# A change to a kernel

A Trainium2 kernel in Tile. Each change is traced through the code before it is run; then its result is given, and at the end why.

## The inputs

From the reference program:

~~~python
D_MODEL = 1024
BATCH = 1
SEQ = 512
DEPTH = 2
CHUNK = 64
N_MIXERS = 2
HEAD_SIZE = 64
N_HEADS = D_MODEL // HEAD_SIZE
D_FF = 4 * D_MODEL
CONV_WIDTH = 3
D_DECAY_LORA = 64
D_AAA_LORA = 64
D_MV_LORA = 32
D_GATE_LORA = 160
N_CONV_LAYERS = (DEPTH + 1) // 2
N_RWKV_LAYERS = DEPTH // 2
N_VRES = max(N_RWKV_LAYERS - 1, 0)
N_MOD = 6
NORM_EPS = 1e-6
GN_EPS = 64e-5
N_A_LAYERS = DEPTH // 2
N_B_LAYERS = DEPTH - N_A_LAYERS
GDN_HEADS = 8
GDN_DK = 128
GDN_DV = 128
GDN_KDIM = GDN_HEADS * GDN_DK
GDN_VDIM = GDN_HEADS * GDN_DV
QKV_DIM = 2 * GDN_KDIM + GDN_VDIM
GDN_PROJ_DIM = QKV_DIM + GDN_VDIM + 2 * GDN_HEADS
CONV_WIDTH_2 = 4
SB_HEADS = 8
SB_DH = D_MODEL // SB_HEADS
SB_DIM = SB_HEADS * SB_DH
Q_BLOCK = 128
D_FF_2 = -(-8 * D_MODEL // (3 * 256)) * 256
EPS = 1e-6
_drawn_inputs = setup_inputs
def setup_inputs(seed=0):
    out = dict(first_inputs(seed))
    for name, value in second_inputs(seed + 1).items():
        if name != "x":
            out[name + "_2"] = value
    return out
def setup_inputs(seed=0):
    import zlib
    import numpy as np
    out = dict(_drawn_inputs(seed))
    spreads = {}
    factors = {'rw_w1': 8.0,
     'rw_w2': 8.0,
     'rw_a0': 7.363,
     'rw_a1': 7.137,
     'rw_a2': 7.176,
     'rw_k_k': 2.97,
     'rw_ln_w': 7.011,
     'rw_ln_b': 8.0,
     'attn_norm_2': 5.245,
     'ffn_norm_2': 5.213,
     'gdn_o_gain_2': 8.0,
     'kv_norm_2': 24.507,
     'k_gain_2': 24.186,
     'sb_q_gain_2': 23.656}
    for name, (base, spread) in spreads.items():
        noise = np.random.default_rng([zlib.crc32(name.encode()), seed]).standard_normal(out[name].shape)
        drawn = base * np.exp(spread * noise) if base else spread * noise
        out[name] = __import__('jax').numpy.asarray(drawn.astype(out[name].dtype))
    for name, factor in factors.items():
        out[name] = (out[name] * factor).astype(out[name].dtype)
    return out
~~~

## The kernel

This version passes the check below. Parts that the changes do not touch are left out, as marked.

~~~python
from contextlib import ExitStack
import numpy as np
import concourse.bass as bass
import concourse.tile as tile
from concourse import mybir
from concourse._compat import with_exitstack
F32 = mybir.dt.float32
F32R = mybir.dt.float32r
AF = mybir.ActivationFunctionType
ALU = mybir.AluOpType
P = 128
S = 512
D = 1024
KD = 8
# ... lines 15 to 88 left out
def layout(I):
    I = {k: np.asarray(v) for k, v in I.items()}
    A = {}
# ... lines 92 to 126 left out
    A["rkv"] = np.concatenate([_blocks(I["rw_w_rkv"][0, i]) for i in range(3)], axis=0)
    A["rwo"] = _blocks(I["rw_w_o"][0])
# ... lines 129 to 131 left out
    l2 = np.zeros((KD, P, 512), np.float32)
    for m in range(KD):
        sl = slice(m * P, (m + 1) * P)
        for q in range(2):
            l2[m, 64 * q:64 * q + 64, :P] = I["rw_w2"][0][:, sl]
            l2[m, 64 * q:64 * q + 64, P:2 * P] = I["rw_a2"][0][:, sl]
        l2[m, :, 2 * P:3 * P] = I["rw_g2"][0][:P, sl]
        for q in range(3):
            l2[m, 32 * q:32 * q + 32, 3 * P:] = I["rw_g2"][0][P:, sl]
    A["l2"] = l2
# ... lines 142 to 151 left out
    A["sout"] = _blocks(I["sb_w_out_2"][0])
    A["fgu"] = np.concatenate(
        [_blocks(_cols(I["ffn_w_gu_2"][i][:, :FF], I["ffn_w_gu_2"][i][:, FF:])) for i in range(2)], axis=0)
    dn = []
    for i in range(2):
        for (a, n) in FCH:
            dn.append(_blocks(I["ffn_w_down_2"][i][a * P:(a + n) * P]).reshape(-1))
    A["fdn"] = np.concatenate(dn)
    return {k: np.ascontiguousarray(v) for k, v in A.items()}
FCH = ((0, 8), (8, 8), (16, 6))
NRAW = 4
# ... lines 163 to 168 stand in the diff
    def __init__(self, ctx, tc, A, out):
        self.ctx, self.tc, self.nc, self.A, self.out = ctx, tc, tc.nc, A, out
        self.const = ctx.enter_context(tc.tile_pool(name="const", bufs=1))
        self.wp = ctx.enter_context(tc.tile_pool(name="wp", bufs=3))
        self.pp = ctx.enter_context(tc.tile_pool(name="pp", bufs=1, space=bass.MemoryType.PSUM))
        nc = self.nc
        self.cst = self.const.tile([P, NCST], F32, name="cst")
        self.vec = self.const.tile([P, NVEC], F32, name="vec")
        nc.sync.dma_start(self.vec, A["vec"])
        self.fill = {}
        for n, w, val in (("onesD", P, 1.0 / D), ("ones1", P, 1.0), ("ones128", P, 1.0 / 128), ("eps6", 1, 1e-6),
# ... lines 180 to 182 left out
        self.x = [self.const.tile([P, S], F32, name=f"x{k}") for k in range(KD)]
# ... lines 184 to 186 left out
        self.sqtag = "t0"
    def C(self, n):
        if n in self.fill:
            return self.fill[n][:, :]
        o, w = CST[n]
        return self.cst[:, o:o + w] if o < NCST else self.cstg[:, o - NCST:o - NCST + w]
    def V(self, n, k=None):
        o = VEC[n]
        return self.vec[:, o:o + KD] if k is None else self.vec[:, o + k:o + k + 1]
    def phase(self, name):
        st = ExitStack()
        self.tmp = st.enter_context(self.tc.tile_pool(name="t" + name, bufs=2))
        return st
    def t(self, pool, tag, shape=(P, S), dt=F32, bufs=None):
        if tag in ("c0", "c1", "c2"):
            bufs = 1
        return pool.tile(list(shape), dt, tag=tag, name=tag, bufs=bufs)
    def ps(self, tag):
        return self.pp.tile([P, S], F32, tag=tag, name=tag, bufs=PSB[tag])
    def psa(self, tag="pA"):
        return self.ps("pA")
    def psm(self):
        return self.ps("mm")
    def wstream(self, src, kt=KD):
        nc = self.nc
        for ap in src:
            raw = self.t(self.wp, "raw", (P, KD, P), F32, NRAW)
            rv = raw[:, :kt, :]
            nc.sync.dma_start(rv, ap.rearrange("p (k c) -> p k c", k=kt))
            yield self.wsplit(rv, kt)
    def wsplit(self, rv, kt=KD, n=P):
        hi = self.t(self.wp, "whi", (P, KD, P), F32R, NSPL)[:, :kt, :n]
        lo = self.t(self.wp, "wlo", (P, KD, P), F32R, NSPL)[:, :kt, :n]
        self.split(rv, hi, lo)
        return hi, lo
    def mm(self, w, ahi, alo, ps=None, kt=KD, start=True, stop=True, msz=P):
        nc = self.nc
        hi, lo = w
        if ps is None:
            ps = self.psm()
        o = ps[:msz, :]
        for k in range(kt):
            for j, (a, b) in enumerate(((hi, ahi), (hi, alo), (lo, ahi))):
                nc.tensor.matmul(o, a[:, k, :], b[k], start=start and k == 0 and j == 0,
                                 stop=stop and k == kt - 1 and j == 2)
        return ps
    def mm2(self, ws, ahi, alo):
        nc = self.nc
        w = [next(ws), next(ws)]
        ps = [self.psm(), self.psm()]
        for k in range(KD):
            for q in range(2):
                hi, lo = w[q]
# ... lines 240 to 242 left out
    def tiles(self, ws, n, ahi, alo):
        for p in self.mm2(ws, ahi, alo):
            yield p
        for _ in range(n - 2):
            yield self.mm(next(ws), ahi, alo)
    def pmul(self, out, a, b, op=ALU.mult):
        self.nc.gpsimd.tensor_tensor(out, a, b, op)
    def split(self, src, hi, lo):
        self.nc.scalar.copy(hi, src)
        self.nc.vector.tensor_tensor(lo, src, hi.bitcast(F32), ALU.subtract)
    def acts(self, pool, tag, n=KD, bufs=None):
        hi = [self.t(pool, f"{tag}h{k}", (P, S), F32R, bufs) for k in range(n)]
        lo = [self.t(pool, f"{tag}l{k}", (P, S), F32R, bufs) for k in range(n)]
        return [h[:, :] for h in hi], [l[:, :] for l in lo]
    def ada_setup(self):
# ... lines 258 to 262 left out
        self.mod = [[self.const.tile([P, KD], F32, name=f"mod{i}{j}") for j in range(6)] for i in range(2)]
    def ada_job(self, i, j, b):
        nc = self.nc
        acc = self.t(self.tmp, "adacc", (P, 256))
        for kk in range(2):
            raw = self.t(self.wp, "raw", (P, KD, P), F32, NRAW).rearrange("p (k q) c -> p k (q c)", q=2)
# ... lines 269 to 276 left out
        ps = self.psa("adaps")
# ... lines 278 to 282 left out
        for _ in range(n):
            if self.pending:
                self.ada_job(*self.pending.pop(0))
    def sumsq(self, k, first):
        nc = self.nc
        if first:
            self.ss = self.t(self.const, "ss")
            nc.scalar.activation(self.ss, self.x[k], AF.Square)
        else:
            sq = self.t(self.tmp, self.sqtag)
            nc.scalar.activation(sq, self.x[k], AF.Square)
            (nc.vector if k == KD - 1 else nc.gpsimd).tensor_tensor(self.ss, self.ss, sq, ALU.add)
    def rstd(self, ps, eps, out=None, scale=-0.5, tag="t1"):
        nc = self.nc
        l = self.t(self.tmp, tag)
        nc.scalar.activation(l, ps, AF.Ln, bias=self.C(eps))
        r = out if out is not None else self.t(self.tmp, "t2" if tag == "t1" else "c2")
        nc.scalar.activation(r, l, AF.Exp, scale=scale)
# ... lines 301 to 304 left out
        nc.scalar.activation(t, r, AF.Square, scale=float(np.sqrt(0.5)))
        nc.vector.scalar_tensor_tensor(t, ps, eps, t, ALU.add, ALU.mult)
        nc.vector.scalar_tensor_tensor(r, t, 1.5, r, ALU.subtract, ALU.mult, reverse0=True)
        return r
    def norm_rstd(self, out=None):
        ps = self.psa("normps")
        self.nc.tensor.matmul(ps, self.C("onesD"), self.ss, start=True, stop=True)
        return self.rstd(ps, "eps6", out)
    def modulated(self, pool, i, j, tag, keep=None):
        nc = self.nc
        r = self.norm_rstd()
        sh, sc = self.mod[i][3 * j], self.mod[i][3 * j + 1]
        G = self.t(self.tmp, "G", (P, KD))
        nc.vector.scalar_tensor_tensor(G, sc, 1.0, self.V(f"norm_g{i}{j}"), ALU.add, ALU.mult)
        hi, lo = (None, None) if keep is not None else self.acts(pool, tag)
# ... lines 320 to 327 left out
    def gained(self, pool, gain, tag):
        nc = self.nc
        hi, lo = self.acts(pool, tag)
# ... lines 331 to 334 left out
    def add_x(self, ps, m, gate=None, last=None):
# ... lines 336 to 342 left out
    def conv_mixer(self):
        nc, A = self.nc, self.A
        with self.phase("cv"), self.tc.tile_pool(name="cv", bufs=1) as pool:
            h = self.modulated(pool, 0, 0, "h")
            yh, yl = self.acts(pool, "y")
            ws = self.tiles(self.wstream([A["cin"][b] for b in range(24)]), 24, *h)
# ... lines 349 to 351 left out
            for pr in range(4):
                cs = []
# ... lines 354 to 377 left out
    def out_proj(self, name, yh, yl, gate=None):
        ws = self.tiles(self.wstream([self.A[name][b] for b in range(8)]), 8, yh, yl)
        for m in range(KD):
            self.add_x(next(ws), m, gate, True)
            self.jobs()
    def out_proj2(self, name, pool, tag, Y, gate=None):
# ... lines 384 to 391 left out
        raw = self.t(self.wp, "raw", (P, KD, P), F32, NRAW)
        self.nc.sync.dma_start(raw, src[:, :, n * P:].rearrange("b p c -> p b c"))
        hi, lo = self.wsplit(raw)
# ... lines 395 to 398 left out
    def mlp(self, i):
        nc, A = self.nc, self.A
        with self.phase("mlp"), self.tc.tile_pool(name="mlp", bufs=1) as pool:
            h = self.modulated(pool, i, 1, "h")
            def up(q):
                hh, hl = self.acts(pool, "g", bufs=2)
                ws = self.tiles(self.wstream([A["mw1"][i * 32 + q * 8 + b] for b in range(8)]), 8, *h)
# ... lines 406 to 415 left out
            def down(q, g):
                ws = self.wstream([A["mw2"][(i * 4 + q) * 8 + b] for b in range(8)])
                for m in range(KD):
                    ps = self.mm(next(ws), *g)
                    self.add_x(ps, m, self.mod[i][5], q == 3)
# ... lines 421 to 428 left out
    def table(self, after=None, name="natural_log_exp_and_others"):
# ... lines 430 to 434 left out
    def inv_scratch(self, dp, n, bufs=2):
        nc = self.nc
        sc = []
        z = self.t(self.wp, "raw", (P, KD, P), F32, NRAW).rearrange("p k c -> p (k c)")[:64, :65]
        nc.gpsimd.memset(z, 0.0)
        for i in range(bufs):
            d1 = dp.tile([n * 65 * 64], F32, name=f"ivd{i}")
            d2 = dp.tile([n * 65 * 64], F32, name=f"ive{i}")
            nc.sync.dma_start(d2[:].rearrange("(n p c) -> p n c", n=n, p=64), z[:, None, :].to_broadcast([64, n, 65]))
            sc.append((d1, d2))
        return sc
    def inv_blocks(self, pool, sc, L, n):
        nc = self.nc
        d1, d2 = sc
        nb = 8 * n
        def diag(d):
            return d[:].rearrange("(u z) -> u z", z=1040)[:, 0:1024].rearrange("u (r k) -> u r k", k=64)[:, :, 0:16]
        def full(d, h):
            v = d[:].rearrange("(c z) -> c z", z=65 * 64)[:, 0:4096].rearrange("c (p k) -> p c k", k=64)
# ... lines 454 to 463 stand in the diff
        for j in range(15):
            k = 15 - j
            self.pmul(T16[:, :k, :j + 1], M[:, j, j + 1:][:, :, None].to_broadcast([nb, k, j + 1]),
                      X16[:, j, :j + 1][:, None, :].to_broadcast([nb, k, j + 1]))
            self.pmul(X16[:, j + 1:, :j + 1], X16[:, j + 1:, :j + 1], T16[:, :k, :j + 1], ALU.add)
            yield None
        nc.sync.dma_start(diag(d2), X16)
        X = self.t(pool, "ivX", (P, n, 64), bufs=2)
        for h in range(2):
            nc.sync.dma_start(X[HALF[h]], full(d2, h))
        yield X
    def inv64(self, pool, L, X, XF):
        nc = self.nc
        tt, mmul = nc.vector.tensor_tensor, nc.tensor.matmul
        n = X.shape[1]
        XT = self.t(pool, "ivXT", (P, n, 64))
        def f2(t):
            return t.rearrange("p n c -> p (n c)")
        def bank():
            return self.ps("pB")[:, 0:64 * n].rearrange("p (n c) -> p n c", n=n)
        nc.vector.transpose(f2(XT), f2(X))
        yield
        for b in (16, 32):
            pt = bank()
            for q in range(n):
                for h in range(2):
                    mmul(pt[HALF[h], q], L[h][:, q], X[HALF[h], q], start=True, stop=True)
            yield
            Tm = self.t(pool, "ivT", (P, n, 64))
            tt(Tm, pt, self.C(f"sv{b}")[:, None, :].to_broadcast([P, n, 64]), ALU.mult)
            yield
            p2 = bank()
            for q in range(n):
                for h in range(2):
                    mmul(p2[HALF[h], q], Tm[HALF[h], q], XT[HALF[h], q], start=True, stop=True)
            yield
            if b == 16:
                tt(XT, XT, p2, ALU.add)
# ... lines 502 to 505 left out
    def inv_dbl(self, pool, L1, LT, LB, n, XF):
        nc = self.nc
        tt = nc.vector.tensor_tensor
# ... lines 509 to 515 left out
        self.pmul(XT, L1, self.C("id64")[:, None, :].to_broadcast([P, n, 64]), ALU.add)
        flip(X, XT)
        b = 2
        while b <= 32:
            pt, p2 = halves(self.ps("pB"))
            msk = self.C(f"lv{b}").rearrange("p (h c) -> p h c", h=2)[:, None, :, :].to_broadcast([P, n, 2, 64])
            T = self.t(pool, "ivT", (P, n, 2, 64))
            for q in range(n):
                nc.tensor.matmul(pt[:, q], LB[:, q], X[:, q], start=True, stop=True)
            tt(T, pt[:, :, None, :].to_broadcast([P, n, 2, 64]), msk, ALU.mult)
            for q in range(n):
                nc.tensor.matmul(p2[:, q], T[:, q].rearrange("p h c -> p (h c)"), XT[:, q], start=True, stop=True)
            if b == 32:
                p1, pe = halves(self.ps("pB"))
                for q in range(n):
                    nc.tensor.matmul(p1[0:64, q], XT[0:64, q], T[0:64, q, 0, :], start=True, stop=True)
                tt(X[0:64], X[0:64], p1[0:64], ALU.add)
            if b < 32:
                tt(XT, XT, p2, ALU.add)
                flip(X, XT)
            else:
                for h in range(2):
                    pr = slice(64 * h, 64 * h + 64)
                    tt(XF[pr, :, pr], XT[pr], p2[pr], ALU.add)
            b *= 2
        for q in range(n):
            nc.tensor.matmul(p1[64:P, q], LT[0:64, q, 64:P], X[0:64, q], start=True, stop=True)
        nc.scalar.copy(X[64:P], p1[64:P])
        for q in range(n):
            nc.tensor.matmul(pe[0:64, q], X[64:P, q], XF[64:P, q, 64:P], start=True, stop=True)
        nc.scalar.copy(XF[0:64, :, 64:P], pe[0:64])
# ... lines 547 to 571 stand in the diff
        rr = self.norm_rstd()
        sh, scl = self.mod[1][0], self.mod[1][1]
        G = self.t(self.tmp, "G", (P, KD))
# ... lines 575 to 597 stand in the diff
                raw = self.t(self.wp, "raw", (P, KD, P), F32, NRAW)[:, :, :n]
                nc.sync.dma_start(raw, A["l1"][:, :, c0:c0 + n])
                w.append(self.wsplit(raw, KD, n))
                c0 += n
            for k in range(KD):
                hi, lo = (self.t(pool, "lx" + x, (P, S), F32R, 2) for x in "hl")
                mixk(j, k, hi, lo)
                for n, (wh, wl), o in zip(ns, w, ps):
                    for q, (a, b) in enumerate(((wh, hi), (wh, lo), (wl, hi))):
                        nc.tensor.matmul(o[:n, :], a[:, k, :], b, start=start and k == 0 and q == 0,
                                         stop=stop and k == KD - 1 and q == 2)
        def small(f, src):
            t = self.t(self.tmp, "t1")
            act(t[0:64, :], src, f)
            o = self.t(keep, f"t{f}", (P, S), F32R)
            nc.scalar.copy(o[0:64, :], t[0:64, :])
            tt(o[64:P, :], t[0:64, :], o[0:64, :].bitcast(F32), ALU.subtract)
            return o
        def kout(m, ps):
            nc.scalar.copy(K[m], ps)
            sq = self.t(self.tmp, "t0")
            act(sq, K[m], AF.Square, scale=self.V("k_k", m))
            pk = self.psa()
# ... lines 621 to 660 stand in the diff
        DEC = float(np.exp(-0.5))
        one65 = self.t(pool, "one65", (P, 8, 65))
        nc.gpsimd.memset(one65, 1.0)
        nc.gpsimd.memset(one65[:, :, 0:1], 0.0)
        omk = self.t(pool, "omk", (P, KD))
        ts(omk, self.V("k_a"), -1.0, 1.0, ALU.mult, ALU.add)
        def T(tag, shape=(P, S), bufs=1, dt=F32):
            return self.t(pool, tag, shape, dt, bufs)
        def v3(t):
# ... lines 670 to 683 stand in the diff
            for nm, T2, c0, o in (("w", Tw, 0, lw[:, :, 1:65]), ("a", Ta, P, a)):
                ps = self.ps("pB")
                mmul(ps, wh[:, c0:c0 + P], T2, start=True, stop=False)
                mmul(ps, wl[0:64, c0:c0 + P], T2[0:64, :], start=False, stop=True)
                e = T("e")
                ts(e, ps, self.V(nm + "0", m), -40.0, ALU.add, ALU.max)
                act(e, e, AF.Exp, scale=-1.0)
                act(e, e, AF.Ln, bias=self.C("one"))
                act(o, v3(e), AF.Exp, scale=-1.0)
            cs = T("cs", (P, 8, 65))
            nc.vector.tensor_tensor_scan(f2(cs), f2(one65), f2(lw), 0.0, ALU.mult, ALU.add)
            cm = T("cm", (P, 8, 65))
            self.pmul(cm, cs, cs[:, :, 32:33].to_broadcast([P, 8, 65]), ALU.subtract)
            ep, em = lw, cs[:, :, 0:64]
            act(ep, cm, AF.Exp, scale=-DEC)
            act(em, cm[:, :, 1:65], AF.Exp, scale=DEC)
            tt(fc[:, 0:7, m], cm[:, 0:7, 64], cm[:, 1:8, 0], ALU.subtract)
            nb = T("nb", (P, 8, 64))
            nc.scalar.copy(nb, nrm[:, m, :][:, :, None].to_broadcast([P, 8, 64]))
            pn = self.psa()
            for c in range(4):
                nc.tensor.transpose(pn[:, c * P:(c + 1) * P], f2(nb[:, 2 * c:2 * c + 2]), self.C("ident"))
            kk = nb
            stt(kk, v3(K[m]), self.V("k_k", m), v3(pn), ALU.mult, ALU.mult)
            k2 = T("k2", (P, 8, 64), 2)
            act(k2, a, AF.Identity, scale=self.V("k_a", m), bias=omk[:, m:m + 1])
            self.pmul(k2, k2, v3(K[m]))
            ar, kb = T("ar", (P, 8, 2, 64), 2), T("kb", (P, 8, 2, 64))
            stt(ar[:, :, 0, :], kk, -1.0, ep[:, :, 0:64], ALU.mult, ALU.mult)
            self.pmul(a, kk, a)
            tt(kb[:, :, 0, :], a, em, ALU.mult)
            self.pmul(kb[:, :, 1, :], k2, em)
            lo, hi = HALF
            nc.sync.dma_start(dr["kb"][hi, :, m], kb[hi])
            for i in range(2):
                nc.sync.dma_start(dr["kb"][lo, :, m, i], kb[lo, :, 1 - i])
            return ep, k2, ar
        def rest(m, ep, k2, ar):
            r = self.mm(next(wr), *mr)
            tt(ar[:, :, 1, :], v3(r), ep[:, :, 1:65], ALU.mult)
            nc.sync.dma_start(dr["ar"][:, :, m], ar)
            bo = T("bo")
# ... lines 726 to 767 stand in the diff
            return x.rearrange("p a t -> p (a t)")
        def heads(ms):
            return [(m, h, HALF[h], HALF[1 - h]) for m in ms for h in range(2)]
        def grp(g):
            return range(4 * g, 4 * g + 4), slice(4 * g, 4 * g + 4)
        def loads(c):
# ... lines 774 to 786 stand in the diff
            O = d["O"] = [T(f"O{h}", (P, KD, 2, 64), NB) for h in range(2)]
            for g in range(2):
                ms, sl = grp(g)
                pg = [self.psa(), self.psa()]
                for m, h, r, _ in heads(ms):
                    mmul(pg[h][:, (m % 4) * P:(m % 4 + 1) * P], f2(KB[r, m]), f2(AR[r, m]), start=True, stop=True)
                yield
                for h in range(2):
                    tt(O[h][:, sl].rearrange("p m a t -> p m (a t)"), pg[h].rearrange("p (m x) -> p m x", m=4),
                       self.C("ms")[:, None, :].to_broadcast([P, 4, P]), ALU.mult)
                yield
        def tokens(c):
            d = t[c]
            NN = d["NN"] = [T(f"NN{h}", bufs=2) for h in range(2)]
            pt = [hc(self.psa()) for _ in range(2)]
            for m, h, r, _ in heads(range(KD)):
                nc.tensor.transpose(pt[h][:, m], f2(d["KB"][r, m]), self.C("ident")[r, r])
            yield
            for h in range(2):
                nc.scalar.copy(NN[h], pt[h])
            yield
        def lts(c):
            O = t[c]["O"]
            return [O[1][HALF[0], :, 0, :], O[0][HALF[1], :, 0, :]]
        def blocks(c):
            for X in self.inv_blocks(pool, sc[c % 2], lts(c), KD):
                yield
            t[c]["X"] = X
        def inverse(c):
            XF = t[c]["XF"] = T("XF", bufs=2)
            yield from self.inv64(pool, lts(c), t[c]["X"], XF)
        def chain(c):
            d = t[c]
            AR, O, UV, NN, XF = d["AR"], d["O"], d["UV"], d["NN"], d["XF"]
            S0 = t["S"] if c else None
            p1, p2 = hc(self.psm()), hc(self.psm())
            rhs = T("rhs")
            Sn = T("S", bufs=2)
            for g in range(2):
                ms, sl = grp(g)
                for m in ms:
                    for _, h, r, w in heads([m]):
                        if c:
                            mmul(p1[w, m], AR[r, m, 0], S0[r, m], start=True, stop=False)
                    for _, h, r, w in heads([m]):
                        mmul(p1[w, m], O[h][r, m, 0], UV[h][r, m], start=c == 0, stop=True)
                yield
                nc.scalar.copy(rhs[:, sl], p1[:, sl])
            yield
            for g in range(2):
                ms, sl = grp(g)
                for m, h, r, w in heads(ms):
                    mmul(p2[w, m], XF[w, m], rhs[w, m], start=True, stop=True)
                yield
                nc.scalar.copy(UV[0][HALF[1], sl], p2[HALF[1], sl])
                nc.vector.tensor_copy(UV[1][HALF[0], sl], p2[HALF[0], sl])
            yield
            p3 = hc(self.psm())
            if c < 7:
                for g in range(2):
                    ms, sl = grp(g)
                    for m, h, r, w in heads(ms):
                        mmul(p3[r, m], NN[h][:, m], UV[h][:, m], start=True, stop=True)
                    yield
                    f = fc[:, c, sl][:, :, None].to_broadcast([P, 4, 64])
                    if c:
                        tt(Sn[:, sl], p3[:, sl], S0[:, sl], ALU.add)
# ... lines 854 to 856 left out
                yield
            py = d["y"] = hc(self.ps("pC"))
            for m in range(KD):
                for _, h, r, w in heads([m]):
                    mmul(py[r, m], UV[h][:, m], O[h][:, m, 1], start=True, stop=c == 0)
                for _, h, r, w in heads([m]):
                    if c:
                        mmul(py[r, m], S0[r, m], AR[r, m, 1], start=False, stop=True)
                if m == 3:
                    yield
            t["S"] = Sn
# ... lines 868 to 878 stand in the diff
            yc = self.t(self.tmp, "c0")
            tt(yc, py, rr, ALU.mult)
            yield
# ... lines 882 to 889 stand in the diff
            gens = list(gens)
            while gens:
                for g in list(gens):
                    if next(g, self) is self:
                        gens.remove(g)
# ... lines 895 to 916 stand in the diff
                                                                   space=bass.MemoryType.DRAM) as dp:
            self.cstg = self.t(pool, "cstg", (P, NCSTG - NCST))
            nc.sync.dma_start(self.cstg, A["cst"][:, NCST:])
            rb = self.t(pool, "rfin")
            self.norm_rstd(rb)
            fa = self.t(pool, "fa", (P, KD))
            nc.vector.tensor_tensor(fa, self.V("final_g"), self.V("attn_norm0"), ALU.mult)
            ah, al = self.gained(pool, lambda k: fa[:, k:k + 1], "a")
            for k in range(KD):
                nc.vector.scalar_tensor_tensor(self.x[k], self.x[k], self.V("final_g", k), rb, ALU.mult, ALU.mult)
                self.sumsq(k, k == 0)
            r12 = self.t(pool, "r12")
            self.norm_rstd(r12)
            nc.vector.tensor_tensor(r12, r12, rb, ALU.mult)
            w = self.t(pool, "gab", (P, KD, 16))
            nc.sync.dma_start(w, A["gab"])
            wh = self.t(pool, "gabh", (P, KD, 16), F32R)
            wl = self.t(pool, "gabl", (P, KD, 16), F32R)
            self.split(w[:, :, :], wh[:, :, :], wl[:, :, :])
            ps = self.mm((wh, wl), ah, al, msz=16)
            ab = self.t(pool, "ab", (16, S))
            nc.vector.tensor_tensor(ab, ps[:16, :], r12[:16, :], ALU.mult)
            pt = self.psa("gt")
            for c in range(4):
                nc.tensor.matmul(pt[:, c * 16:(c + 1) * 16], ab[:, c * P:(c + 1) * P], self.C("ident")[:16, :16],
                                 start=True, stop=True)
            nat = self.t(pool, "gnat", (P, 4, 16))
            nc.scalar.copy(nat, pt[:, :64].rearrange("p (c h) -> p c h", c=4))
# ... lines 945 to 950 left out
            nc.vector.tensor_tensor(z, nat[:, :, 8:16], hd[:, None, 8:16].to_broadcast([P, 4, 8]), ALU.add)
# ... lines 952 to 954 left out
            pt = self.psa("gt")
# ... lines 956 to 974 left out
            O = [self.t(pool, f"o{k}") for k in range(KD)]
            ws = self.wstream([A["gin"][b] for b in range(32)])
# ... lines 977 to 986 left out
    def softplus(self, out, z, pool, tag, shape, zlin=None):
# ... lines 988 to 990 left out
        nc.scalar.activation(e, e, AF.Exp, scale=-1.0)
# ... lines 992 to 998 left out
        nc.scalar.activation(e, e, AF.Exp, scale=-1.0)
        nc.scalar.activation(e, e, AF.Ln, bias=self.C("one")[:n])
        nc.scalar.activation(e, e, AF.Exp, scale=-1.0)
# ... lines 1002 to 1005 left out
    def gdn_head(self, pool, hd, ws, ah, al, r12, pads, rows, XT, beta, ngc, kdc, O):
        nc = self.nc
        tt, stt, ts = nc.vector.tensor_tensor, nc.vector.scalar_tensor_tensor, nc.vector.tensor_scalar
        def T(tag, shape=(P, S), bufs=1):
            return self.t(pool, tag, shape, F32, bufs)
        def v3(a):
            return a.rearrange("p (c t) -> p c t", c=4)
# ... lines 1013 to 1040 left out
        ps = self.mm(next(ws), ah, al)
# ... lines 1042 to 1045 left out
        kb = T("kb")
# ... lines 1047 to 1056 left out
        pk, pv = self.psa("pkt"), self.psa("pvt")
# ... lines 1058 to 1076 left out
        po = self.ps("pO")
# ... lines 1078 to 1080 left out
            pp = self.ps("pC")
# ... lines 1082 to 1107 left out
        pn = self.ps("pC")
# ... lines 1109 to 1112 left out
    def ffn(self, i, last=False):
        nc, A = self.nc, self.A
        with self.phase("ffn"), self.tc.tile_pool(name="ffn", bufs=1) as pool:
            rb = self.t(pool, "rb")
            ah, al = self.gained(pool, lambda k: self.V(f"ffn_norm{i}", k), "a")
            self.norm_rstd(rb)
            ws = self.tiles(self.wstream([A["fgu"][i * 44 + b] for b in range(44)]), 44, ah, al)
            def up(n):
                hh, hl = self.acts(pool, "g", bufs=2)
                for m in range(n):
                    pg, pu = next(ws), next(ws)
# ... lines 1124 to 1153 left out
    def sb(self):
        nc, A, tc = self.nc, self.A, self.tc
        with self.phase("sb"), tc.tile_pool(name="sb", bufs=1) as pool:
            kh, kl = self.gained(pool, lambda k: self.V("kv_norm", k), "kv")
            qh, ql = self.gained(pool, lambda k: self.V("attn_norm1", k), "qa")
            rb = self.t(pool, "rb")
# ... lines 1160 to 1165 left out
            O = [self.t(pool, f"o{k}") for k in range(KD)]
            ws = self.wstream([A["skvq"][b] for b in range(24)])
# ... lines 1168 to 1170 left out
    def sb_head(self, pool, h, ws, ka, qa, rb, qg, O):
        nc = self.nc
        tt, stt = nc.vector.tensor_tensor, nc.vector.scalar_tensor_tensor
        def T(tag, shape=(P, S), bufs=1):
            return self.t(pool, tag, shape, F32, bufs)
# ... lines 1176 to 1187 left out
        ps = self.mm(next(ws), *ka)
# ... lines 1189 to 1191 left out
        pv = self.psa("pv")
# ... lines 1193 to 1197 left out
        po = self.ps("pO")
# ... lines 1199 to 1201 left out
        for i in range(3, -1, -1):
            n = S - i * P
            sl = slice(i * P, S)
            pz = self.ps("pB")
# ... lines 1206 to 1211 left out
            sh, sl_ = (self.t(pool, "sph" + x, (P, S), F32R, 2) for x in "hl")
            self.split(sp[:, :n], sh[:, :n], sl_[:, :n])
            pc = self.ps("pC")
# ... lines 1215 to 1236 left out
    def run(self, phases=None):
        self.start = self.phase("st")
        nc = self.nc
        on = (lambda n: phases is None or n in phases)
        self.ada_setup()
        self.table(self.last_act)
        jord = (1, 0, 2, 3, 4, 5)
        order = [(i, j, b) for i in range(2) for j in jord for b in range(4)]
        self.pending = order
        for k in range(KD):
            self.sumsq(k, k == 0)
        if on("conv") or on("mlp0"):
            self.jobs(8)
            nc.sync.dma_start(self.cst, self.A["cst"][:, 0:NCST])
        else:
            self.pending = self.pending[24:] if on("rwkv") or on("mlp1") else []
            nc.sync.dma_start(self.cst, self.A["cst"][:, 0:NCST])
            self.jobs(24)
        if not on("conv"):
            if on("mlp0"):
                self.jobs(16)
            if on("rwkv"):
                self.jobs(24)
        self.start.close()
        if on("conv"):
            self.conv_mixer()
        if on("mlp0"):
            self.mlp(0)
        if on("rwkv"):
            self.rwkv()
        if on("mlp1"):
            self.mlp(1)
        if on("gdn"):
            self.gdn()
        if on("ffn0"):
            self.ffn(0, last=phases is not None and "ffn1" not in phases and "sb" not in phases)
        if on("sb"):
            self.sb()
        if on("ffn1"):
            self.ffn(1, True)
        elif not (phases is not None and phases[-1] == "ffn0"):
            for k in range(KD):
                self.nc.sync.dma_start(self.out[k], self.x[k])
# ... lines 1280 to 1297 left out
~~~

## The check

Each version is built for the chip and then run in the instruction-level simulator with its race detector on. The run must end, and the outputs must be finite and agree with the reference within bounds. A version can fail by a data race, a semaphore race, a deadlock, NaN or inf, wrong values, a read of memory that it has not written, or a refusal by the build. The simulator fills memory that was never written with NaN and refuses most reads of bytes that still belong to an earlier tile. Tile gives a tile its slot at its first write; tiles of one tag take their slots in the order in which the code first writes them, while other ready work may be reordered; a deadlock over slots is found when the kernel is built.

## Change 1, to the kernel above

~~~diff
--- before.py
+++ after.py
@@ -163,6 +163,8 @@
 NSPL = 2
 PSB = {"mm": 2, "pA": 2, "pB": 2, "pC": 1, "pO": 1}
 HALF = (slice(0, 64), slice(64, P))
+TH = S // 2
+TOK = (slice(0, TH), slice(TH, S))
 class Ctx:
     pass
 class Kern:
@@ -454,10 +456,10 @@
             return v[:, n * h:n * h + n]
         for h in range(2):
             nc.sync.dma_start(full(d1, h), L[h])
-        M = self.t(pool, "ivM", (nb, 16, 16), bufs=2)
+        M = self.t(pool, "ivM", (nb, 16, 16))
         nc.sync.dma_start(M, diag(d1))
         yield None
-        X16 = self.t(pool, "ivX16", (nb, 16, 16), bufs=2)
+        X16 = self.t(pool, "ivX16", (nb, 16, 16))
         T16 = self.t(pool, "ivT16", (nb, 16, 16))
         nc.gpsimd.memset(X16, 0.0)
         nc.gpsimd.memset(X16.rearrange("p i j -> p (i j)")[:, 0:256:17], 1.0)
@@ -547,25 +549,27 @@
     def rwkv(self):
         nc, A, tc = self.nc, self.A, self.tc
         with ExitStack() as outer:
+            def pool(name, st=None, side=None):
+                return (st or outer).enter_context(tc.tile_pool(name=name, bufs=1, side=side, reuse_waits="tile"))
             dp = outer.enter_context(tc.tile_pool(name="rd", bufs=1, space=bass.MemoryType.DRAM))
             dr = {n: dp.tile(sh, F32, name="s" + n) for n, sh in (
-                ("ar", [P, 8, KD, 2, 64]), ("kb", [P, 8, KD, 2, 64]), ("v", [4, P, 2, KD, 64]),
-                ("g1", [P, 8, KD, 64]), ("g2", [P, 8, KD, 64]))}
+                ("ar", [P, 8, KD, 2, 64]), ("kb", [P, 8, KD, 2, 64]))}
+            for n, sh in (("v", [2, P, 2, KD, 64]), ("g1", [P, 4, KD, 64]), ("g2", [P, 4, KD, 64])):
+                dr[n] = [dp.tile(sh, F32, name=f"s{n}{i}") for i in range(2)]
             sc = self.inv_scratch(dp, 16)
-            keep = outer.enter_context(tc.tile_pool(name="rk", bufs=1))
-            fc = self.t(keep, "fc", (P, 8, KD))
-            with tc.tile_pool(name="rm", bufs=1) as mix:
-                with self.phase("ra"), tc.tile_pool(name="ra", bufs=1) as pool:
-                    f = self.rwkv_first(mix, pool)
-                with self.phase("rf"), tc.tile_pool(name="rf", bufs=1) as pool:
+            fc = self.t(pool("rk"), "fc", (P, 8, KD))
+            half = [ExitStack() for _ in range(2)]
+            late = [pool(f"rv{i}", half[i], "right") for i in (1, 0)][::-1]
+            with ExitStack() as st:
+                mix = pool("rm", st)
+                with self.phase("ra"), ExitStack() as s2:
+                    f = self.rwkv_first(mix, pool("ra", s2), late)
+                with self.phase("rf"), ExitStack() as s2:
                     self.table(self.last_act)
-                    self.rwkv_factors(pool, dr, fc, *f)
-            yk = outer.enter_context(tc.tile_pool(name="ry", bufs=1))
-            Y = [self.t(yk, "y" + x, (P, KD, S), F32R) for x in "hl"]
-            with self.phase("rb"), tc.tile_pool(name="rb", bufs=1) as pool:
-                self.wkv(pool, dr, sc, fc, Y)
-                self.out_proj("rwo", *[[y[:, k, :] for k in range(KD)] for y in Y], self.mod[1][2])
-    def rwkv_first(self, keep, pool):
+                    self.rwkv_factors(pool("rf", s2), dr, fc, *f)
+            K, mv, Tg, Tg2 = f[0], f[3], *f[-2:]
+            self.wkv(pool, half, dr, sc, fc, K, mv, Tg, Tg2)
+    def rwkv_first(self, keep, pool, late):
         nc, A = self.nc, self.A
         tt, stt, ts = nc.vector.tensor_tensor, nc.vector.scalar_tensor_tensor, nc.vector.tensor_scalar
         act = nc.scalar.activation
@@ -575,23 +579,30 @@
         stt(G, scl, 1.0, self.V("norm_g10"), ALU.add, ALU.mult)
         h = [self.t(pool, f"hh{k}", (P, S + 1)) for k in range(KD)]
         xx = [self.t(pool, f"xx{k}") for k in range(KD)]
-        mv, mr = self.acts(keep, "mv"), self.acts(keep, "mr")
+        mr = self.acts(keep, "mr")
+        mv = [[[self.t(late[i], f"m{x}{k}", (P, TH), F32R) for k in range(KD)] for x in "hl"] for i in range(2)]
         nrm = self.t(keep, "nrm", (P, KD, 8))
-        K = [self.t(keep, f"k{m}") for m in range(KD)]
+        K = [self.t(late[1], f"k{m}") for m in range(KD)]
         def mixk(j, k, hi, lo):
             t = self.t(self.tmp, "t3")
             stt(t, xx[k], self.V(f"mu{j}", k), h[k][:, 1:], ALU.mult, ALU.add)
-            self.split(t, hi, lo)
-        def mix(j, mx):
-            for k in range(KD):
-                mixk(j, k, mx[0][k], mx[1][k])
+            nc.scalar.copy(hi, t)
+            (nc.gpsimd if k % 2 else nc.vector).tensor_tensor(lo, t, hi.bitcast(F32), ALU.subtract)
+        def mixv(j, k):
+            t = self.t(self.tmp, "t3")
+            stt(t, xx[k], self.V(f"mu{j}", k), h[k][:, 1:], ALU.mult, ALU.add)
+            for i in range(2):
+                nc.scalar.copy(mv[i][0][k], t[:, TOK[i]])
+            for i in range(2):
+                (nc.gpsimd if i else nc.vector).tensor_tensor(mv[i][1][k], t[:, TOK[i]], mv[i][0][k].bitcast(F32),
+                                                              ALU.subtract)
         for k in range(KD):
             nc.gpsimd.memset(h[k][:, 0:1], 0.0)
             xn = self.t(self.tmp, "t0")
             self.pmul(xn, self.x[k], rr)
             act(h[k][:, 1:], xn, AF.Identity, bias=sh[:, k:k + 1], scale=G[:, k:k + 1])
             (tt if k % 2 else nc.gpsimd.tensor_tensor)(xx[k], h[k][:, :S], h[k][:, 1:], ALU.subtract)
-            mixk(2, k, mv[0][k], mv[1][k])
+            mixv(2, k)
         def lora(j, c0, ns, ps, start=True, stop=True):
             w = []
             for n in ns:
@@ -621,40 +632,50 @@
             for c in range(4):
                 nc.tensor.matmul(pk[:, 2 * c:2 * c + 2], sq[:, c * P:(c + 1) * P], self.C("hsel"), start=True, stop=True)
             ts(nrm[:, m, :], pk[:, 0:8], 1e-24, None, ALU.max)
-        ws = self.tiles(self.wstream([A["rkv"][8 + b] for b in range(8)]), 8, *mv)
+        ws = self.wstream([A["rkv"][8 + b] for b in range(8)])
+        def ktile(m):
+            w = next(ws)
+            ps = self.psm()
+            for i in range(2):
+                self.mm(w, *mv[i], ps=ps[:, TOK[i]])
+            kout(m, ps)
         for m in range(2):
-            kout(m, next(ws))
+            ktile(m)
         pw = self.ps("pB")
         lora(1, 0, (P,), (pw,), stop=False)
-        kout(2, next(ws))
+        ktile(2)
         lora(4, P, (P,), (pw,), start=False)
-        kout(3, next(ws))
+        ktile(3)
         Tw, Ta = small(AF.Tanh, pw[0:64, :]), small(AF.Copy, pw[64:P, :])
         pg, pg2 = self.ps("pB"), self.ps("pC")
         lora(5, 2 * P, (P, 32), (pg, pg2))
-        kout(4, next(ws))
+        ktile(4)
         t = self.t(self.tmp, "t1")
         sig = [act(t, pg, AF.Sigmoid)]
-        Tg = [self.t(keep, "tg" + x, (P, S), F32R) for x in "hl"]
-        self.split(t[:, :], *[g[:, :] for g in Tg])
+        Tg = [[self.t(late[i], "tg" + x, (P, TH), F32R) for x in "hl"] for i in range(2)]
+        for i in range(2):
+            self.split(t[:, TOK[i]], *Tg[i])
         t = self.t(self.tmp, "t1")
         sig.append(act(t[0:32, :], pg2[0:32, :], AF.Sigmoid))
-        Tg2 = self.t(keep, "tg2", (P, S), F32R)
-        nc.scalar.copy(Tg2[0:32, :], t[0:32, :])
-        nc.scalar.copy(Tg2[64:96, :], t[0:32, :])
-        tt(Tg2[32:64, :], t[0:32, :], Tg2[0:32, :].bitcast(F32), ALU.subtract)
-        kout(5, next(ws))
-        mix(0, mr)
+        Tg2 = [self.t(late[i], "tg2", (P, TH), F32R) for i in range(2)]
+        for i in range(2):
+            nc.scalar.copy(Tg2[i][0:32, :], t[0:32, TOK[i]])
+            nc.scalar.copy(Tg2[i][64:96, :], t[0:32, TOK[i]])
+            tt(Tg2[i][32:64, :], t[0:32, TOK[i]], Tg2[i][0:32, :].bitcast(F32), ALU.subtract)
+        ktile(5)
+        for k in range(KD):
+            mixk(0, k, mr[0][k], mr[1][k])
         for m in range(6, 8):
-            kout(m, next(ws))
+            ktile(m)
         with ExitStack() as es:
             for i in sig:
                 es.enter_context(self.tc.issue_after(i.ins))
             self.last_act = act(nrm[:, :, :], nrm[:, :, :], AF.Sqrt)
         nc.vector.reciprocal(nrm[:, :, :], nrm[:, :, :])
-        mix(3, mv)
+        for k in range(KD):
+            mixv(3, k)
         return K, nrm, mr, mv, Tw, Ta, Tg, Tg2
-    def rwkv_factors(self, pool, dr, fc, K, nrm, mr, mv, Tw, Ta, Tg, Tg2):
+    def rwkv_factors(self, pool, dr, fc, K, nrm, mr, mv, Tw, Ta, *_):
         nc, A = self.nc, self.A
         tt, stt, ts = nc.vector.tensor_tensor, nc.vector.scalar_tensor_tensor, nc.vector.tensor_scalar
         act, mmul = nc.scalar.activation, nc.tensor.matmul
@@ -670,14 +691,8 @@
             return t.rearrange("p (c t) -> p c t", c=8)
         def f2(t):
             return t.rearrange("p c t -> p (c t)")
-        def w2(m, c0):
-            raw = self.t(self.wp, "raw", (P, KD, P), F32, NRAW).rearrange("p k c -> p (k c)")[:, :256]
-            nc.sync.dma_start(raw, A["l2"][m][:, c0:c0 + 256])
-            hl = [T(f"l2{x}", (P, 256), 2, F32R) for x in "hl"]
-            self.split(raw, *hl)
-            return hl
         def keys(m):
-            wh, wl = w2(m, 0)
+            wh, wl = self.narrow(pool, m, 0, 2)
             lw = T("lw", (P, 8, 65), 2)
             nc.gpsimd.memset(lw[:, :, 0:1], 0.0)
             a = T("a", (P, 8, 64))
@@ -726,42 +741,66 @@
             stt(v3(bo), v3(r), self.V("r_k", m), k2, ALU.mult, ALU.mult)
             pb = self.psa()
             mmul(pb, self.C("bd1"), bo, start=True, stop=True)
-            wh, wl = w2(m, 256)
-            pg = self.ps("pC")
-            for q, (a, b) in enumerate(((wh, Tg[0]), (wh, Tg[1]), (wl, Tg[0]))):
-                mmul(pg, a[:, 0:P], b, start=q == 0, stop=False)
-            nc.vector.tensor_copy(wh[64:96, P:], wl[64:96, P:].bitcast(F32))
-            mmul(pg, wh[0:96, P:], Tg2[0:96, :], start=False, stop=True)
-            g1 = T("g1")
-            act(g1, pg, AF.Copy, scale=self.V("ln_w", m))
-            nc.sync.dma_start(dr["g1"][:, :, m], v3(g1))
-            vps = self.mm(next(wv), *mv)
-            v = T("v")
-            nc.scalar.copy(v, vps)
-            g2 = T("g2")
-            tt(g2, pb, v, ALU.mult)
-            stt(g2, g2, self.V("ln_b", m), pg, ALU.add, ALU.mult)
-            nc.sync.dma_start(dr["g2"][:, :, m], v3(g2))
-            pt = self.ps("pO")
-            for q in range(4):
-                mmul(pt[:, q * P:(q + 1) * P], v[:, q * P:(q + 1) * P], self.C("bdc"), start=True, stop=True)
-            vt = T("vt")
-            nc.scalar.copy(vt, pt)
-            for q in range(4):
-                nc.sync.dma_start(dr["v"][q][:, :, m], vt[:, q * P:(q + 1) * P].rearrange("p (h f) -> p h f", h=2))
-        wr, wv = (self.wstream([A["rkv"][n * 8 + b] for b in range(8)]) for n in (0, 2))
+            nc.scalar.copy(K[m], pb)
+        wr = self.wstream([A["rkv"][b] for b in range(8)])
         nxt = keys(0)
         for m in range(KD):
             cur, nxt = nxt, keys(m + 1) if m < KD - 1 else None
             rest(m, *cur)
         act(fc[:, 0:7, :], fc[:, 0:7, :], AF.Exp, scale=-DEC)
-    def wkv(self, pool, dr, sc, fc, Y):
+    def narrow(self, pool, m, c0, bufs):
+        raw = self.t(self.wp, "raw", (P, KD, P), F32, NRAW).rearrange("p k c -> p (k c)")[:, :256]
+        self.nc.sync.dma_start(raw, self.A["l2"][m][:, c0:c0 + 256])
+        hl = [self.t(pool, f"l2{x}", (P, 256), F32R, bufs) for x in "hl"]
+        self.split(raw, *hl)
+        return hl
+    def values(self, pool, ws, i, m, dr, pb, mv, Tg, Tg2):
+        nc = self.nc
+        mmul = nc.tensor.matmul
+        w = next(ws)
+        wh, wl = self.narrow(pool, m, 256, 1)
+        nc.vector.tensor_copy(wh[64:96, P:], wl[64:96, P:].bitcast(F32))
+        yield
+        ps = self.ps("pB")
+        vps, pg = ps[:, :TH], ps[:, TH:]
+        for k in range(KD):
+            for j, (a, b) in enumerate(((0, 0), (0, 1), (1, 0))):
+                mmul(vps, w[a][:, k, :], mv[i][b][k], start=k == 0 and j == 0, stop=k == KD - 1 and j == 2)
+            yield
+        for q, (a, b) in enumerate(((wh[:, 0:P], Tg[i][0]), (wh[:, 0:P], Tg[i][1]), (wl[:, 0:P], Tg[i][0]),
+                                    (wh[0:96, P:], Tg2[i][0:96, :]))):
+            mmul(pg, a, b, start=q == 0, stop=q == 3)
+        yield
+        def T(tag, bufs=1):
+            return self.t(pool, tag, (P, TH), F32, bufs)
+        def v3(t):
+            return t.rearrange("p (c t) -> p c t", c=4)
+        v, g1, g2, vt = T("v", 2), T("g1"), T("g2"), T("vt")
+        nc.scalar.copy(v, vps)
+        nc.scalar.activation(g1, pg, AF.Copy, scale=self.V("ln_w", m))
+        nc.sync.dma_start(dr["g1"][i][:, :, m], v3(g1))
+        self.pmul(g2, pb[m][:, TOK[i]], v)
+        nc.vector.scalar_tensor_tensor(g2, g2, self.V("ln_b", m), pg, ALU.add, ALU.mult)
+        nc.sync.dma_start(dr["g2"][i][:, :, m], v3(g2))
+        pt = self.ps("pB")
+        for q in range(2):
+            mmul(pt[:, q * P:(q + 1) * P], v[:, q * P:(q + 1) * P], self.C("bdc"), start=True, stop=True)
+        yield
+        nc.scalar.copy(vt, pt[:, :TH])
+        for q in range(2):
+            nc.sync.dma_start(dr["v"][i][q][:, :, m], vt[:, q * P:(q + 1) * P].rearrange("p (h f) -> p h f", h=2))
+        yield
+    def wkv(self, mkpool, half, dr, sc, fc, pb, mv, Tg, Tg2):
         nc = self.nc
         tt = nc.vector.tensor_tensor
         mmul = nc.tensor.matmul
         t = {}
+        end = ExitStack()
+        pool = mkpool("rb", end)
+        pool2 = []
         def T(tag, shape=(P, KD, 64), bufs=1):
-            return self.t(pool, tag, shape, F32, bufs)
+            return self.t(pool2[0] if tag in ("UV0", "UV1", "g1", "g2", "NN0", "NN1", "rhs", "S") else pool,
+                          tag, shape, F32, bufs)
         def hc(ps):
             return ps.rearrange("p (m c) -> p m c", c=64)
         def f2(x):
@@ -774,13 +813,13 @@
             AR, KB = T("AR", (P, KD, 2, 64), NB), T("KB", (P, KD, 2, 64), 2)
             nc.sync.dma_start(KB, dr["kb"][:, c])
             nc.sync.dma_start(AR, dr["ar"][:, c])
-            UV = [T(f"UV{h}", bufs=2) for h in range(2)]
+            t[c] = dict(AR=AR, KB=KB)
+        def vloads(c):
+            i = c // 4
+            UV = t[c]["UV"] = [T(f"UV{h}", bufs=2) for h in range(2)]
             for h in range(2):
-                nc.sync.dma_start(UV[h][HALF[h]], dr["v"][c // 2][HALF[c % 2], h])
-            g = [T(f"g{i}", bufs=2) for i in (1, 2)]
-            for i in range(2):
-                nc.sync.dma_start(g[i], dr[f"g{i + 1}"][:, c])
-            t[c] = dict(AR=AR, KB=KB, UV=UV, g=g)
+                nc.sync.dma_start(UV[h][HALF[h]], dr["v"][i][c // 2 % 2][HALF[c % 2], h])
+            yield
         def gram(c):
             d = t[c]
             AR, KB = d["AR"], d["KB"]
@@ -868,11 +907,14 @@
             yield
         def norm(c):
             d = t.pop(c)
-            py, g = f2(d["y"]), [f2(x) for x in d["g"]]
+            g = [f2(T(f"g{i}")) for i in (1, 2)]
+            for i in range(2):
+                nc.sync.dma_start(g[i], f2(dr[f"g{i + 1}"][c // 4][:, c % 4]))
+            py = f2(d["y"])
             sq = self.t(self.tmp, "c1")
             nc.scalar.activation(sq, py, AF.Square)
             yield
-            pv = self.ps("pO")
+            pv = self.psa()
             mmul(pv, self.C("bdm"), sq, start=True, stop=True)
             yield
             rr = self.rstd(pv, "epsg", tag="c1")
@@ -882,8 +924,21 @@
             self.pmul(yc, yc, g[0])
             self.pmul(yc, yc, g[1], ALU.add)
             yield
-            cs = slice(64 * c, 64 * c + 64)
-            self.split(hc(yc), *[y[:, :, cs] for y in Y])
+            cs = slice(64 * (c % 4), 64 * (c % 4) + 64)
+            self.split(hc(yc), *[y[:, :, cs] for y in Y[c // 4]])
+            yield
+        def oproj(i, b):
+            w = next(wo)
+            yield
+            ps = self.ps("pB")[:, :TH]
+            for k in range(KD):
+                for j, (a, y) in enumerate(((0, 0), (0, 1), (1, 0))):
+                    mmul(ps, w[a][:, k, :], Y[i][y][:, k, :], start=k == 0 and j == 0, stop=k == KD - 1 and j == 2)
+                yield
+            x = self.x[b][:, TOK[i]]
+            nc.vector.scalar_tensor_tensor(x, ps, self.mod[1][2][:, b:b + 1], x, ALU.mult, ALU.add)
+            if i:
+                self.sumsq(b, b == 0)
             yield
         NB = 3
         def run(*gens):
@@ -895,22 +950,53 @@
         def seq(*gens):
             for g in gens:
                 yield from g
+        wv = self.wstream([self.A["rkv"][16 + b] for b in range(8)] * 2)
+        wo = self.wstream([self.A["rwo"][b] for b in range(8)] * 2)
+        Y = [None, None]
+        def vals(i, ms):
+            for m in ms:
+                yield from self.values(work[0], wv, i, m, dr, pb, mv, Tg, Tg2)
+        def outs(i, bs):
+            for b in bs:
+                yield from oproj(i, b)
+        work = [mkpool("rw0", half[0], "right")]
+        self.sqtag = "c0"
         for c in range(-2, 9):
-            if c < 0:
-                loads(c + 2)
-            elif c + 2 < 8:
+            if c == 0:
+                half[0].close()
+                work[0] = mkpool("rw1", half[1], "right")
+                end.enter_context(self.phase("rb"))
+                pool2.append(mkpool("rc", end))
+                Y[0] = [self.t(pool2[0], "y" + x, (P, KD, TH), F32R) for x in "hl"]
+                run(vloads(0), tokens(0))
+            if c == 4:
+                half[1].close()
+                Y[1] = [self.t(mkpool("ry", end, "right"), "y" + x, (P, KD, TH), F32R) for x in "hl"]
+            if c + 2 < 8:
                 loads(c + 2)
             st = []
             if 0 <= c < 8:
                 st.append(chain(c))
+            if 0 <= c < 7:
+                st.append(tokens(c + 1))
             if 0 <= c - 1 < 8:
                 st.append(norm(c - 1))
             if 0 <= c + 1 < 8:
                 st.append(inverse(c + 1))
             if 0 <= c + 2 < 8:
                 st.append(seq(gram(c + 2), blocks(c + 2)))
-                st.append(tokens(c + 2))
+            if c < 0:
+                st.append(vals(0, range(4 * c + 8, 4 * c + 12)))
+            elif c < 4:
+                st.append(seq(vals(1, range(2 * c, 2 * c + 2)), vloads(c + 1)))
+            elif c < 8:
+                st.append(outs(0, range(2 * c - 8, 2 * c - 6)))
+            if 4 <= c < 7:
+                st.append(vloads(c + 1))
             run(*st)
+        run(outs(1, range(KD)))
+        self.sqtag = "t0"
+        end.close()
     def gdn(self):
         nc, A, tc = self.nc, self.A, self.tc
         with self.phase("gd"), tc.tile_pool(name="gd", bufs=1) as pool, tc.tile_pool(name="gdd", bufs=1,
~~~

### Trace

1. The diff in order:
   - `TH`=256 and `TOK` are added.
   - `ivM` and `ivX16` drop to one buffer.
   - `rwkv` gets left and right pools. `late` is rv0/rv1 on the right, and `v`/`g1`/`g2` in DRAM are split into halves.
   - `rwkv_first` puts `mv`, `Tg`, `Tg2` (by token half) and `K` in `late`, and adds `mixv` and `ktile` (half-bank matmuls in "mm").
   - `rwkv_factors` loses the value and gate work and stores `pb` into `K[m]`.
   - `narrow` and `values` are new (tag pB, `l2h`/`l2l`, `v`, `g1`, `g2`, `vt`).
   - In `wkv`, `vloads` is split from `loads`, and `tokens` moves one trip later.
   - `norm` loads g itself, takes pA for `pv`, and writes `Y[c // 4]`.
   - `oproj` is new (pB, `x`, `sumsq`), as are the scheduling loop and the pool closings.

2. `ivM` and `ivX16` with one buffer: does a second tile come too early? `blocks(c+2)` runs once per trip and `run` drains it. The next trip's DMA into `ivM` comes after every `pmul` that reads the old one. It costs overlap only.

3. Pool order. The right side opens rv1, rv0, then rw0 into `half[0]`. At c=0 `half[0].close()` removes rw0 and then rv0, and rw1 goes on above rv1. At c=4 `half[1].close()` removes rw1 and rv1, and ry opens. On the left the order is rk, rb, trb, rc, and `end` closes in reverse. Both sides are last in, first out. `mr`, `nrm`, `Tw` and `Ta` die with rm, and `wkv` takes only `f[0]`, `f[3]` and `f[-2:]`, which are K, mv, Tg and Tg2, all in `late`. rv1 holds K until c=4, and the last `vals(1, ...)` runs at c=3. No use outlives its pool.

4. `self.tmp` at c=-2 and -1: phase rf is closed by then. The printed lines of `gram`, `blocks`, `inverse` and `values` take their SBUF tiles from `pool`, `work[0]` and `self.wp`. A few lines of `inv64` are left out. `norm` and `sumsq` use `self.tmp` only from c=1, after `self.phase("rb")`.

5. `ktile`: does the second `start` damage the first half? Group i=0 writes columns 0:256 with its 24 matmuls and ends before group i=1 begins. The Trainium skill's PSUM page says that a first matmul clears the bits of the whole bank but not the data, so columns 0:256 keep their finished sums. In `values`, `vps` ends before `pg` starts, and the same rule closes that.

6. `K[m]` overwritten by `pb`: `keys(m)` reads `K[m]` for `kk` and `k2`. `rest(m)` comes after it, and `keys(m+1)` reads `K[m+1]`. No later reader wants the old value. `pmul(g2, pb[m][:, TOK[i]], v)` on GpSimd has SBUF operands only.

7. `values` operands: `wh` is [128,256] from l2 columns 256:512. `wh[0:96, P:]` meets `Tg2[i][0:96, :]`, whose rows 0:32, 32:64 and 64:96 are all written. `v3` splits 256 into 4×64, matching `dr["g1"][i][:, :, m]` = [128,4,64]. `dr["v"][i][q][:, :, m]` is [128,2,64], and `vloads` reads `[c // 2 % 2][HALF[c % 2], h]`. For c=5 that gives i=1, q=0, lower half 64:128, which is tokens 320:384. Correct.

8. Ring tags:
   - KB has two slots, so `loads(c+2)` takes the slot of KB(c). `tokens(c)` reads it on trip c-1, and `tokens(0)` runs before `loads(2)`.
   - UV(c+1) takes the slot of UV(c-1), whose chain has drained.
   - NN follows the same pattern.
   - Values exist when needed: `vals(0, ...)` covers 0:4 at c=-2 and 4:8 at c=-1. `vals(1, ...)` covers 6:8 at c=3 before `vloads(4)` in the same `seq`.

9. pB across generators: `values` holds a bank for about ten rounds while `inverse` takes others. Is there a cycle? The remaining matmuls and reads of the `values` bank depend on `mv`, `Tg` and its own g tiles, not on the inverse, so the bank can always be released. No cycle appears in the printed lines.

10. `oproj` and `Y`: who writes the columns it reads? `norm(c)` writes `cs = slice(64 * (c % 4), 64 * (c % 4) + 64)` of `Y[c // 4]`. Chunk 3 therefore writes `Y[0][:, :, 192:256]`. `norm` is started as `norm(c - 1)`, so `norm(3)` runs on trip c=4. `outs(0, range(2 * c - 8, 2 * c - 6))` starts on that same trip with b=0 and 1. Does `run` put the reads after the write?
    - `run` calls `next` on each generator once per round. The list at c=4 is chain(4), tokens(5), norm(3), inverse(5), seq(gram(6), blocks(6)), outs(0, 0..1), vloads(5).
    - `norm(3)`: round 1 loads g and does the Square, round 2 the `bdm` matmul, round 3 `rstd` and `yc`, round 4 the two `pmul`s, round 5 `self.split(hc(yc), ...)`.
    - `oproj(0,0)`: round 1 is `w = next(wo)` and a yield. Round 2 issues the three k=0 matmuls on `Y[0][y][:, 0, :]`, all 256 columns. Rounds 3 and 4 issue k=1 and k=2. Round 5 issues k=3, after the split of that round.
    
    So nine matmuls (k=0, 1, 2) read columns 192:256 of `Y[0]` before any instruction in the code has written them.

11. Could Tile's ordering rescue this? Dependencies come from the access history in code order. A read that precedes the write gets no wait on it, and the later split becomes a write-after-read that waits for the matmuls. That makes the wrong order firm instead of leaving a race. Nothing else writes these columns: `Y[0]` is allocated at c=0, and norm(0), norm(1) and norm(2) wrote only 0:192. `Y[0]` lies in rc, opened on the left where rf tiles stood before, so the bytes may still belong to an earlier tile or may never have been written.

12. The second half: `run(outs(1, range(KD)))` follows the loop, and norm(7) drains at c=8, so `Y[1]` is complete. `sumsq` runs with i=1, after both halves of `x[b]`. These places hold.

13. Weighing: pools, tags, banks and DRAM halves close. The fault in step 10 does not depend on the schedule. On trip 4 the first output block multiplies chunk 3's columns of `Y[0]`, for k=0 to 2, before norm(3) has split them in. The simulator should stop at that read of unwritten or foreign bytes, before any NaN could travel to `x`.

Verdict before the run: it reads memory that it has not written, or goes out of bounds (chance of passing: 4 in 100).

### Result

The version read memory that it had not written, or went out of bounds.

~~~text
RuntimeError: Attempt to read data for sbuf tensor yh_7078 (id: 1207) accessed memory that's potentially conflicting with
  - ar_6286 (line 205, id: 1097)
~~~

## Trying a fix

Step 10 found it: `outs(0, ...)` on trip 4 reads `Y[0]` columns 192:256 before `norm(3)`'s split. The refused tensor `yh_7078` is that hi tile, and `ar_6286` is the old `ar` tile. Starting `outs(0, ...)` on trip 5, after `norm(3)` has drained, puts every read after its write.

~~~diff
--- before.py
+++ after.py
@@ -990,6 +990,6 @@
             elif c < 4:
                 st.append(seq(vals(1, range(2 * c, 2 * c + 2)), vloads(c + 1)))
-            elif c < 8:
-                st.append(outs(0, range(2 * c - 8, 2 * c - 6)))
+            elif c > 4:
+                st.append(outs(0, range(2 * c - 10, 2 * c - 8)))
             if 4 <= c < 7:
                 st.append(vloads(c + 1))
~~~

Trips 5 to 8 take blocks 0:2, 2:4, 4:6 and 6:8, so the eight blocks are each done once and `wo` is used in order before `outs(1, ...)`. All four columns groups of `Y[0]` are written by the end of trip 4. No tile or pool is added. The remaining risk is a later fault, in `Y[1]` or the final `sumsq`, that the stop on trip 4 hid. Chance of passing: 85 in 100.

The patched version passed the check.

The run confirms that starting `outs(0, ...)` on trip 5 removes the refused read; the patched version was not run on a chip. The patch cures the fault, since `norm(3)` has drained before any block reads `Y[0]`. It gives up the overlap of the first two blocks with trip 4 and moves blocks 6 and 7 to trip 8, where only `norm(7)` runs beside them. The rest of the change stays.

## Why change 1 failed

The deciding rules come from the code, where the read precedes the write, so the access history gives it no wait, and from the check's refusal of bytes that still belong to an earlier tile. Before the change `out_proj` was called after `wkv` had finished, so every column was written. By the code's order a chip would multiply stale bytes of earlier tiles, in the refused read those of `ar`, into tokens 192:256 of the first output block, so it is harmed too (not run).

The trace in hindsight. Step 10 decided it, and its count of rounds holds. Step 11 left open whether the bytes "may still belong to an earlier tile or may never have been written"; the message settles it as `ar`, a tile of rf as the step guessed.

The patched version changes only on which trips the eight blocks of `outs(0, ...)` run. Its pass also settles, in the build and the simulator and for that schedule, the doubts of steps 3, 5, 8 and 9 on pools, half-bank groups, slots and the pB cycle. Steps 4 and 9 rested partly on left-out lines of `inv64`.

To carry over. When generators are interleaved round by round and one now consumes a tile that another fills in pieces, count the rounds up to the last piece's write and compare them with the consumer's first full-width read, above all on the trip where both start.
